# A change to a kernel

A Trainium2 kernel in Tile for eight cores. Each change is traced through the code before it is run; then its result is given, and at the end why.

## The inputs

From the reference program:

~~~python
D_MODEL = 2048
BATCH = 1
SEQ = 256
DEPTH = 1
H_A = 8
KV_A = 2
HPG_A = H_A // KV_A
HD_A = 128
L_CMP = 32
STRIDE_CMP = 16
L_SEL = 64
N_SEL = 8
WIN_A = 512
H_B = 8
KV_B = 2
HPG_B = H_B // KV_B
HD_B = 64
WIN_B = 128
H_C = 4
HD_C = 128
BLK_C = 256
TOPK_C = 3
Q_BLOCK = 128
GATHER_CHUNK = 64
N_GROUPS = 4
EXP_PER_GROUP = 8
N_EXPERTS = N_GROUPS * EXP_PER_GROUP
D_EXPERT = 256
TOPK_EXPERT = 2
LN_EPS = 1e-5
NEG_INF = -1e30
Q_A_W = H_A * HD_A
KV_A_W = 3 * 2 * KV_A * HD_A
GATE_A_W = 3 * H_A
Q_B_W = H_B * HD_B
KV_B_W = KV_B * HD_B
C_W = H_C * HD_C
MERGE_W = 3 * D_MODEL
IN_WIDTHS = (Q_A_W, KV_A_W, GATE_A_W, Q_B_W, KV_B_W, KV_B_W, C_W, C_W, C_W, MERGE_W)
D_IN = sum(IN_WIDTHS)
kernel_name = 'hybrid_nsa_swa_moba_hmoe'
~~~

The reference program's inputs, by name, type and shape, before any split over the cores:

~~~text
x: bfloat16 [1, 256, 2048]
w_in: bfloat16 [1, 2048, 11032]
nsa_cmp_pos: bfloat16 [1, 2, 32, 128]
nsa_cmp_w: bfloat16 [1, 2, 32, 128, 128]
sink_b: bfloat16 [1, 8]
w_br_a: bfloat16 [1, 1024, 2048]
w_br_b: bfloat16 [1, 512, 2048]
w_br_c: bfloat16 [1, 512, 2048]
w_out: bfloat16 [1, 2048, 2048]
ln1_g: bfloat16 [1, 2048]
ln1_b: bfloat16 [1, 2048]
w_group: bfloat16 [1, 2048, 4]
b_group: bfloat16 [1, 4]
w_router: bfloat16 [1, 2048, 32]
b_router: bfloat16 [1, 32]
w_gate: bfloat16 [1, 32, 2048, 256]
w_up: bfloat16 [1, 32, 2048, 256]
w_down: bfloat16 [1, 32, 256, 2048]
ln2_g: bfloat16 [1, 2048]
ln2_b: bfloat16 [1, 2048]
~~~

## The kernel

This version passes the check below. Parts that the changes do not touch are left out, as marked.

~~~python
import contextlib
import numpy as np
import ml_dtypes
from concourse import mybir
import concourse.bass as bass
BF = mybir.dt.bfloat16
F32 = mybir.dt.float32
ACT = mybir.ActivationFunctionType
ALU = mybir.AluOpType
AX = mybir.AxisListType
ds = bass.ds
CORES = ("core_a", "core_b", "hbm")
G8 = [list(range(8))]
ALPHA = 2.0 ** 0.25
EPS = 1e-5
NEG = -1e30
CAP = 64
WBUFS = 12
INF = 4
ENGS = [mybir.EngineType.PE, mybir.EngineType.Activation, mybir.EngineType.DVE, mybir.EngineType.Pool, mybir.EngineType.SP]
def input_shard_spec():
    return {
        "w_br_a": (None, None, CORES),
        "w_br_b": (None, None, CORES),
        "w_br_c": (None, None, CORES),
        "w_out": (None, CORES, None),
        "w_gate": (None, CORES, None, None),
        "w_up": (None, CORES, None, None),
        "w_down": (None, CORES, None, None),
    }
def _rows_table():
    return np.repeat(np.eye(4), 32, 1).astype(np.float32).astype(ml_dtypes.bfloat16)
def _index_table():
    out = np.zeros((8, 16), np.int32)
    out[:, 0] = [1536, 1792, 2048, 2304, 1024, 1280, 768, 3096]
    out[:, 1] = [2584, 2968, 0, 384, 3352, 3736, 4120, 4504]
    out[:, 2] = [2 + 16, 2 + 16, 2 + 16, 3 + 16, 3 + 16, 3 + 16, 12, 13]
    for pid in range(8):
        for r in range(8):
            m3 = 3 if pid in (2, 3) else 0
            out[pid, 3 + r] = ((pid + r // 2) & (3 - m3)) + (m3 & (r % 3))
    return out
# ... lines 43 to 57 left out
def kernel(tc, ins, outs):
    nc = tc.nc
    SYNC = mybir.DependencyInfo(mybir.DependencyClass.Sync, mybir.DependencyReason.DATA)
# ... lines 61 to 63 left out
    with contextlib.ExitStack() as es:
        wp = es.enter_context(tc.sbuf_pool(name="wp", bufs=WBUFS))
        one = es.enter_context(tc.sbuf_pool(name="one", bufs=1))
        psp = es.enter_context(tc.psum_pool(name="psp", bufs=8))
        def bank(name, shape, dt=F32):
            return psp.tile(shape, dt, name=name, tag="bank")
        def wtile(name, shape):
            return wp.tile(shape, BF, name=name, tag="w")
# ... lines 72 to 74 left out
        def wload(out, in_, inflight=3):
            if tiny:
                tload(*tiny.pop(0))
            d = nc.sync.dma_start(out=out, in_=in_)
            if len(stream) >= inflight:
                tc.add_manual_dep(d.ins, stream[-inflight].ins.name, SYNC, reason="pace")
            if hold:
                tc.add_manual_dep(d.ins, hold.pop(), SYNC, reason="exchange first")
            stream.append(d)
            return d
        def sload(out, in_):
            nc.scalar.dma_start(out=out, in_=in_)
        def tload(out, in_):
            nc.sync.dma_start(out=out, in_=in_)
        xn = one.tile([128, 2, 2048], BF, name="xn", tag="N")
        xv = ins["x"][0].rearrange("(c p) d -> p c d", p=128)
        cmr = one.tile([128, 128], F32, name="cmr", tag="mu")
        nc.gpsimd.iota(cmr[:], pattern=[[1, 128]], base=0, channel_multiplier=-1, allow_small_or_imprecise_dtypes=True)
        cb = one.tile([128, 256], BF, name="cb")
        idb, tri = cb[:, 0:128], cb[:, 128:256]
        cmr32 = one.tile([128, 4, 32], F32, name="cmr32")
        nc.gpsimd.iota(cmr32[:], pattern=[[0, 4], [1, 32]], base=0, channel_multiplier=-1, allow_small_or_imprecise_dtypes=True)
        cf = one.tile([128, 256], F32, name="cf")
        idf, blk = cf[:, 0:128], cf[:, 128:256]
        def constants():
            nc.vector.tensor_scalar(idf, cmr[:], 0.0, None, op0=ALU.is_equal)
            c32 = cmr32[:].rearrange("p a b -> p (a b)")
            nc.vector.tensor_scalar(tri, c32, 0.0, None, op0=ALU.is_gt)
            for q in range(4):
                qs = slice(32 * q, 32 * q + 32)
                nc.vector.tensor_scalar(blk[qs], c32[qs], -32.0 * q, 1.0 / 2048, op0=ALU.is_equal, op1=ALU.mult)
# ... lines 106 to 108 left out
        ones = one.tile([128, 128], BF, name="ones")
        nc.gpsimd.memset(ones[:], 0.0)
        nc.gpsimd.memset(ones[0:32], 1.0)
        iot = one.tile([128, CAP, 4], BF, name="iot")
        nc.gpsimd.iota(iot[:], pattern=[[1, CAP], [0, 4]], base=0, channel_multiplier=0, allow_small_or_imprecise_dtypes=True)
        key = one.tile([128, 256], F32, name="key", tag="s3")
        nc.gpsimd.iota(key[:], pattern=[[1, 256]], base=0, channel_multiplier=0, allow_small_or_imprecise_dtypes=True)
        kce = one.tile([128, 15], F32, name="kce")
        nc.gpsimd.iota(kce[:], pattern=[[16, 15]], base=31, channel_multiplier=0, allow_small_or_imprecise_dtypes=True)
        sc = one.tile([128, 12], F32, name="sc")
        class Regs:
            def __init__(self, eng):
                self.pid = eng.partition_id()
                self.made = {}
            def __getattr__(self, k):
                if k not in self.made:
                    sa, pid = nc.s_assert_within, self.pid
                    self.made[k] = {
                        "grp": lambda: sa(pid >> 2, 0, 1),
                        "hlf": lambda: sa(pid >> 1, 0, 3),
                        "par": lambda: sa(pid & 1, 0, 1),
                        "six": lambda: sa((self.hlf + 1) >> 2, 0, 1),
                        "two": lambda: sa((self.hlf + 3) >> 2, 0, 1),
                        "mid": lambda: sa((self.hlf & 1) - self.six, 0, 1),
                        "four": lambda: sa(pid & 3, 0, 3),
                        "third": lambda: sa((pid * 11) >> 5, 0, 2),
                    }[k]()
                return self.made[k]
        rok = sc[:, 5:6]
        def table(eng, pid_, col, lo, hi):
            return eng.value_load(tab_d[ds(pid_, 1), col:col + 1], min_val=lo, max_val=hi)
        rs = Regs(nc.sync)
        pid = rs.pid
        col_a = table(nc.sync, pid, 0, 0, 3096)
        col_b = table(nc.sync, pid, 1, 0, 4504)
        wv = ins["w_in"][0].rearrange("(k p) c -> p k c", p=128)
        wia = wtile("wia", [128, 16, 256])
        for q in range(4):
            wload(wia[:, 4 * q:4 * q + 4], wv[:, 4 * q:4 * q + 4, ds(col_a, 256)], 5)
        lnr = one.tile([4, 4, 512], BF, name="lnr", tag="s7")
        for i, nm in enumerate(("ln1_g", "ln1_b", "ln2_g", "ln2_b")):
            tiny.append((lnr[:, i], ins[nm][0].rearrange("(q f) -> q f", q=4)))
        sel4 = one.tile([4, 128], BF, name="sel4")
        tiny.append((sel4[:], sel4_d[:, :]))
        snk = one.tile([128, 8], BF, name="snk")
        tiny.append((snk[:], ins["sink_b"][0:1, :].partition_broadcast(128)))
        wib = []
        for q in range(2):
            t = wtile(f"wib{q}", [128, 8, 384])
            for hf in range(2):
                kk = 8 * q + 4 * hf
                wload(t[:, 4 * hf:4 * hf + 4], wv[:, kk:kk + 4, ds(col_b, 384)], INF)
            wib.append(t)
        cw = one.tile([128, 2, 4, 128], BF, name="cw", tag="s4")
        for kv in range(2):
            wload(cw[:, kv], ins["nsa_cmp_w"][0, kv].rearrange("l d e -> d l e")[:, ds(pid * 4, 4), :], INF)
        cp8 = one.tile([8, 128], BF, name="cp8")
        for kv in range(2):
            tiny.append((cp8[kv * 4:kv * 4 + 4, :], ins["nsa_cmp_pos"][0, kv][ds(pid * 4, 4), :]))
        wga = one.tile([128, 16, 24], BF, name="wga")
        wload(wga[:], wv[:, :, 2560:2584], INF)
        def wquarter(t, v, n=16):
            for q in range(0, n, 4):
                wload(t[:, q:q + 4], v[:, q:q + 4], INF)
        wmg = []
        def load_mg(i):
            t = wtile(f"wmg{i}", [128, 16, 256])
            for q in range(0, 16, 4):
                wload(t[:, q:q + 4], wv[:, q:q + 4, ds(4888 + i * 2048 + pid * 256, 256)], INF)
            wmg.append(t)
        load_mg(0)
        rb = one.tile([128, 36], BF, name="rb")
        tiny.append((rb[:, 0:4], ins["b_group"][0:1, :].partition_broadcast(128)))
        tiny.append((rb[:, 4:36], ins["b_router"][0:1, :].partition_broadcast(128)))
        load_mg(1)
        load_mg(2)
        wbab = wtile("wbab", [128, 16, 256])
        wba, wbb = wbab[:, 0:8], wbab[0:64, 8:16]
        wquarter(wba, ins["w_br_a"][0].rearrange("(k p) c -> p k c", p=128), 8)
        wload(wbb, ins["w_br_b"][0].rearrange("(k p) c -> p k c", p=64), INF)
        wbc = one.tile([128, 4, 256], BF, name="wbc")
        wload(wbc[:], ins["w_br_c"][0].rearrange("(k p) c -> p k c", p=128), INF)
        wo = wtile("wo", [128, 2, 2048])
        wov = ins["w_out"][0].rearrange("(k p) c -> p k c", p=128)
        for hf in range(4):
            wload(wo[:, hf // 2, hf % 2 * 1024:hf % 2 * 1024 + 1024], wov[:, hf // 2, hf % 2 * 1024:hf % 2 * 1024 + 1024], INF)
        wrf = one.tile([128, 8, 2, 32], BF, name="wrf")
        wload(wrf[:], ins["w_router"][0].rearrange("(c p j) e -> p c j e", p=128, j=2), INF)
        wgf = one.tile([128, 8, 2, 4], BF, name="wgf")
        wload(wgf[:], ins["w_group"][0].rearrange("(c p j) e -> p c j e", p=128, j=2), INF)
        wg, wu, wd = [None] * 4, [None] * 4, [None] * 4
        def after(op, n=INF):
            hold.extend([op.ins.name] * n)
        def load_gu(e):
            for nm, lst in (("w_gate", wg), ("w_up", wu)):
                lst[e] = wtile(f"{nm}{e}", [128, 16, 256])
                for q in range(4):
                    pieces.append((lst[e], ins[nm][0, e].rearrange("(k p) c -> p k c", p=128), 4 * q))
        def load_pieces(n):
            for t, v, q in pieces[:n]:
                wload(t[:, q:q + 4], v[:, q:q + 4], INF)
            del pieces[:n]
        pieces = []
        def load_down():
            for e in range(4):
                wd[e] = wtile(f"wdn{e}", [128, 2, 4, 2, 256])
            for h in range(2):
                for e in range(4):
                    v = ins["w_down"][0, e].rearrange("(k p) (q h c) -> p k q h c", p=128, q=4, h=2)
                    for f in range(2):
                        wload(wd[e][:, f, :, h], v[:, f, :, h], INF)
        load_gu(0)
        load_gu(1)
        load_pieces(12)
        es.enter_context(tc.manual_schedule(engines={mybir.EngineType.PE, mybir.EngineType.Activation,
                                                     mybir.EngineType.DVE, mybir.EngineType.Pool}))
        wrm = one.tile([128, 512], BF, name="wrm", tag="th0")
        nc.vector.memset(wrm[:], 0.0)
        def warm(n, after=None):
            pw_ = bank("pwarm", [128, 512])
            for _ in range(n):
                nc.tensor.matmul(pw_[:], lhsT=wrm[:, 0:128], rhs=wrm[:], start=True, stop=True)
        nc.vector.tensor_scalar(idb, cmr[:], 0.0, None, op0=ALU.is_equal)
        rv, ra, rp = Regs(nc.vector), Regs(nc.scalar), Regs(nc.gpsimd)
        nc.scalar.dma_start(out=sc[:], in_=sc_d[ds(ra.pid, 1), :, :].rearrange("a p f -> p (a f)"))
        zbsel = [None] * 8
        zeng = [nc.vector, nc.scalar, nc.gpsimd] * 3
        early = (0, 2, 3, 5)
        def block_of(r):
            zbsel[r] = table(zeng[r], (rv, ra, rp)[r % 3].pid, 3 + r, 0, 3)
        for r in early:
            block_of(r)
        warm(7)
        rt = Regs(nc.tensor)
        i_qa = table(nc.tensor, rt.pid, 2, 12, 19)
        xT = one.tile([128, 16, 256], BF, name="xT", tag="X")
        for c in range(2):
            for hb in range(2):
                pt = bank("pxt", [128, 8, 128], BF)
                for j in range(8):
                    k = hb * 8 + j
                    nc.tensor.transpose(pt[:, j, :], xn[:, c, k * 128:(k + 1) * 128], idb)
                dst = xT[:, hb * 8:hb * 8 + 8, c * 128:(c + 1) * 128]
                if hb == 0:
                    nc.vector.tensor_copy(dst, pt[:])
                else:
                    nc.scalar.copy(dst, pt[:])
        for k_ in ("grp", "par", "six", "two"):
            getattr(rt, k_)
        bias = one.tile([128, 926], BF, name="bias", tag="s6")
        b_n0, b_n1 = bias[:, 0:128], bias[:, 128:384]
        b_c = [bias[:, 384:399], bias[:, 399:414]]
        b_b1, b_cc = bias[:, 414:670], bias[:, 670:926]
        dist = one.tile([128, 256], F32, name="dist", tag="sg0")
        far = one.tile([128, 256], F32, name="far", tag="sg1")
        def alibi(out, keys, n, t, slope):
            d = dist[:, 0:n]
            nc.vector.tensor_scalar(d, keys, sc[:, t:t + 1], sc[:, slope:slope + 1], op0=ALU.subtract, op1=ALU.mult)
            nc.vector.scalar_tensor_tensor(out, d, NEG, d, op0=ALU.mult, op1=ALU.min)
        def biases():
            alibi(b_n0, key[:, 0:128], 128, 8, 6)
            alibi(b_n1, key[:], 256, 9, 6)
            alibi(b_cc, key[:], 256, 10, 7)
            nc.vector.tensor_scalar(far[:], key[:], sc[:, 8:9], NEG, op0=ALU.is_le, op1=ALU.mult)
            nc.vector.tensor_tensor(b_b1, b_n1, far[:], op=ALU.add)
        biases()
        zs = one.tile([128, 6, 256], BF, name="zs", tag="s5")
        nc.gpsimd.memset(zs[:, 5:6], 0.0)
        zb = one.tile([128, 8, 256], BF, name="zb", tag="zb")
        selx = one.tile([128, 4, 128], BF, name="selx", tag="th1")
        nc.gpsimd.memset(selx[:], 0.0)
        for q in range(4):
            nc.gpsimd.tensor_copy(selx[:, q, 32 * q:32 * q + 32], idb[:, ds(rp.four * 32, 32)])
        om = one.tile([128, 512], BF, name="om")
        onef = one.tile([128, 128], F32, name="onef")
        nc.gpsimd.memset(onef[:], 1.0)
        mhalf = one.tile([128, 1], F32, name="mhalf")
        nc.gpsimd.memset(mhalf[:], -0.5)
        zr = one.tile([128, 24, 256], BF, name="zr", tag="Z")
        zra, zrb = zr[:, 0:16].rearrange("p (r a) t -> p r a t", a=2), zr[:, 16:24]
        cva = one.tile([128, 8, 62], F32, name="cva", tag="s8")
        tg = one.tile([128, 3, 2, 256], BF, name="tg")
        gate_work = [(i, m, q) for i in range(3) for q in range(2) for m in range(2)]
        pgs = {}
        def merge_gates(n):
            for _ in range(n):
                i, m, q = gate_work.pop(0)
                if q == 0:
                    pgs[i, m] = bank("pg", [128, 256])
                for k in range(8 * q, 8 * q + 8):
                    nc.tensor.matmul(pgs[i, m][:], lhsT=wmg[i][:, k, m * 128:(m + 1) * 128], rhs=xT[:, k, :],
                                     start=(k == 0), stop=(k == 15))
                if q == 1:
                    nc.scalar.activation(tg[:, i, m], pgs[i, m][:], ACT.Tanh, scale=0.5)
        def zdyn(b, t0=0, n=256):
            tt = slice(t0, t0 + n) if isinstance(t0, int) else ds(t0, n)
            return zr[:, ds(b, 1), tt].rearrange("p a t -> p (a t)")
        nmx = one.tile([128, 9], F32, name="nmx")
        sm = one.tile([128, 9], F32, name="sm")
        rr = one.tile([128, 9], F32, name="rr")
        widths = [15, 128, 128, 15, 256, 256, 128, 256, 256]
        pb = [one.tile([128, w], BF, name=f"pb{u}") for u, w in enumerate(widths)]
        def pu(u):
            return pb[u][:]
        def logits(ps, b, q, k):
            nc.tensor.matmul(ps, lhsT=idb, rhs=b, start=True, stop=False)
            nc.tensor.matmul(ps, lhsT=q, rhs=k, start=False, stop=True)
        def softmax(u, src):
            nc.scalar.activation(pu(u), src, ACT.Exp, bias=nmx[:, u:u + 1], accum_out=sm[:, u:u + 1])
        def finish(us, gate=None, step=1):
            sl = slice(us[0], us[-1] + 1, step)
            nc.vector.reciprocal(rr[:, sl], sm[:, sl])
            if gate is not None:
                nc.vector.tensor_tensor(rr[:, sl], rr[:, sl], gate, op=ALU.mult)
            for u in us:
                eng = nc.gpsimd if u == 7 else nc.vector
                eng.tensor_scalar(pu(u), pu(u), rr[:, u:u + 1], None, op0=ALU.mult)
        def negmax(sl, src):
            nc.vector.tensor_reduce(nmx[:, sl], src, axis=AX.X, op=ALU.max, negate=True)
        pT = one.tile([128, 11, 128], BF, name="pT", tag="s2")
        tu = [(4, 0), (4, 1), (5, 0), (5, 1), (1, 0), (2, 0), (8, 0), (8, 1), (6, 0), (7, 0), (7, 1)]
        idx = {ub: n for n, ub in enumerate(tu)}
        def transposes(lo, hi, eng):
            pt = bank("ptr", [128, hi - lo, 128], BF)
            for n in range(lo, hi):
                u, kk = tu[n]
                nc.tensor.transpose(pt[:, n - lo, :], pu(u)[:, kk * 128:(kk + 1) * 128], idb)
            eng(pT[:, lo:hi], pt[:])
        with tc.collective(replica_groups=G8, shared_outs=[zr[:], cva[:]], sems=3) as cc:
# ... lines 338 to 360 left out
            lnq = one.tile([128, 4, 512], BF, name="lnq", tag="s8b")
# ... lines 362 to 366 left out
            def own_x(q):
                nc.tensor.matmul(pxo[:], lhsT=selx[:, q], rhs=own[:, q * 512:q * 512 + 512], start=(q == 0), stop=(q == 3))
            own_x(0)
            own_x(1)
            warm(2)
            pcp = bank("pcp", [128, 8], BF)
            nc.tensor.transpose(pcp[:], cp8[:], idb[0:8, 0:8])
            cpT = one.tile([128, 8], BF, name="cpT")
# ... lines 375 to 385 left out
            cvs = one.tile([128, 62], F32, name="cvs")
            nc.vector.tensor_copy(cvs[:], pcv[:].rearrange("p a b -> p (a b)"))
            inc3 = cc.remote_dma_broadcast_einops(cva[:], cvs[:], remote_sem=cc.sems[2], repeat="R p f -> S p R f")
            vn = one.tile([128, 4, 2, 128], BF, name="vn", tag="s3")
# ... lines 390 to 402 left out
            kbt = one.tile([64, 256], BF, name="kbt")
            nc.scalar.copy(kbt[:], pqb[:])
            xres = one.tile([128, 2, 256], F32, name="xres", tag="s1")
# ... lines 406 to 413 left out
            ga = one.tile([128, 2, 24], F32, name="ga")
            nc.scalar.activation(ga[:], pga[:], ACT.Tanh, scale=0.5)
            gs = one.tile([128, 2, 3], F32, name="gs")
            nc.vector.tensor_scalar(gs[:], ga[:, :, ds(rv.pid * 3, 3)], 0.5, 0.5, op0=ALU.mult, op1=ALU.add)
            nc.vector.tensor_tensor(gs[:, 0, 0:1], gs[:, 0, 0:1], rok, op=ALU.mult)
            skf = one.tile([128, 2], F32, name="skf")
# ... lines 420 to 427 left out
            gbf = one.tile([128, 2, 4, 4], F32, name="gbf")
# ... lines 429 to 447 left out
            qb = one.tile([64, 256], BF, name="qb")
# ... lines 449 to 456 left out
        cvr = one.tile([128, 2, 31], F32, name="cvr")
        nc.vector.tensor_reduce(cvr[:].rearrange("p a b -> p (a b)"), cva[:].rearrange("p r f -> p f r"), axis=AX.X, op=ALU.add)
        kvcT = one.tile([128, 2, 15], BF, name="kvcT")
# ... lines 460 to 470 left out
        vcn = one.tile([15, 128], BF, name="vcn")
# ... lines 472 to 482 left out
        pcT = one.tile([15, 2, 128], BF, name="pcT")
# ... lines 484 to 489 left out
        esk = one.tile([128, 2], F32, name="esk")
# ... lines 491 to 510 left out
        oall = one.tile([128, 8, 512], BF, name="oall", tag="R1")
        with tc.collective(replica_groups=G8, shared_outs=[oall[:]], sems=2) as cc:
# ... lines 513 to 525 left out
            gw = one.tile([128, 16, 36], F32, name="gw")
            cpr = one.tile([128, 2, 36], F32, name="cpr")
            bw = one.tile([128, 16, 36], F32, name="bw", tag="s2")
            cc.wait_inc(cc.sems[1], inc2, acquire=[oall[:, :, 0:256]])
            cc.wait_inc(cc.sems[0], inc, acquire=[oall[:, :, 256:512]])
        mg = one.tile([128, 2, 256], BF, name="mg")
        mus = [one.tile([128, 3, 256], F32, name=f"mu{m}", tag=("mu", "zb")[m]) for m in range(2)]
        osh = one.tile([64, 8, 256], BF, name="osh", tag="s7")
# ... lines 534 to 559 left out
            def mms(s2_, a, m):
                for q in range(4):
                    nc.tensor.matmul(pps_[s2_][32 * q:32 * q + 32, a], lhsT=lhs(m, 2 * s2_ + a), rhs=rhs(m, q, h),
                                     start=(m == 0), stop=(m == 1))
# ... lines 564 to 580 left out
        def send_half(cc, ysrc, ydst, h):
            return cc.remote_dma_broadcast_einops(ydst[:, h], ysrc[:, h], remote_sem=cc.sems[h], rearrange="R p S f -> S p R f")
        sq = one.tile([128, 256], F32, name="sq")
        def sum_half(nm, ydst, h):
            pys = bank(nm + "s", [128, 256])
            for r in range(8):
                nc.tensor.matmul(pys[:], lhsT=idb, rhs=ydst[:, h, r], start=(r == 0), stop=(r == 7))
            return pys
        def moment_half(pst, st, h):
            nc.tensor.matmul(pst[:], lhsT=blk, rhs=st[:, h], start=(h == 0), stop=(h == 1))
        def moments(nm, pst):
            nmean = one.tile([128, 1], F32, name=nm + "nmean")
            nc.vector.tensor_scalar(nmean[:], pst[:, 0:1], -1.0, None, op0=ALU.mult)
            var = one.tile([128, 1], F32, name=nm + "var")
            nc.vector.scalar_tensor_tensor(var[:], nmean[:], pst[:, 0:1], pst[:, 1:2], op0=ALU.mult, op1=ALU.add)
            nc.vector.tensor_scalar(var[:], var[:], 0.0, EPS, op0=ALU.max, op1=ALU.add)
            rstd = one.tile([128, 1], F32, name=nm + "rstd")
            nc.gpsimd.tensor_tensor(rstd[:], var[:], mhalf[:], op=ALU.pow)
            return nmean[:], rstd
        y1 = one.tile([128, 2, 8, 256], BF, name="y1", tag="N")
        ya1 = one.tile([128, 2, 8, 256], BF, name="ya1", tag="R2")
        with tc.collective(replica_groups=G8, shared_outs=[ya1[:]], sems=2) as cc:
# ... lines 603 to 606 left out
                incs.append(send_half(cc, y1, ya1, h))
            after(last)
            load_gu(2)
            load_gu(3)
            load_pieces(8)
            for i, t in ((0, gw), (1, bw)):
                nc.vector.tensor_reduce(cpr[:, i], t[:].rearrange("p c e -> p e c"), axis=AX.X, op=ALU.add)
            warm(6)
            pcs = bank("pcs", [128, 72])
            nc.tensor.matmul(pcs[:], lhsT=onef[:], rhs=cpr[:].rearrange("p a b -> p (a b)"), start=True, stop=True)
            csum = one.tile([128, 36], F32, name="csum")
            nc.vector.tensor_copy(csum[:], pcs[:, 0:36])
            crow = one.tile([128, 36], F32, name="crow")
            nc.vector.tensor_tensor(crow[:], pcs[:, 36:72], rb[:], op=ALU.add)
            for h in range(2):
                cc.wait_inc(cc.sems[h], incs[h], acquire=[ya1[:, h]])
        z1 = one.tile([128, 2, 256], F32, name="z1", tag="s3")
        zg = one.tile([128, 2, 256], F32, name="zg", tag="s5")
        zT = one.tile([128, 2, 2, 128], F32, name="zT", tag="s2")
        st1 = one.tile([128, 2, 2], F32, name="st1")
        plg = bank("plg", [128, 36])
        def z_half(h, pys):
            nc.vector.scalar_tensor_tensor(z1[:, h], pys[:], 0.5, xres[:, h], op0=ALU.mult, op1=ALU.add,
                                           accum_out=st1[:, h, 0:1])
            nc.scalar.activation(sq[:], z1[:, h], ACT.Square, accum_out=st1[:, h, 1:2])
            nc.gpsimd.tensor_tensor(zg[:, h], z1[:, h], lnq[:, 0, h * 256:(h + 1) * 256], op=ALU.mult)
        def zt_half(h):
            pzt = bank("pzt", [128, 2, 128])
            zv = z1[:, h].rearrange("p (f j) -> p j f", j=2)
            for j in range(2):
                nc.tensor.transpose(pzt[:, j, :], zv[:, j], idf)
            nc.vector.tensor_copy(zT[:, h], pzt[:])
        def logit_half(h):
            for j in range(2):
                for q in range(4):
                    nc.tensor.matmul(plg[32 * q:32 * q + 32, :], lhsT=zT[:, h, j, 32 * q:32 * q + 32], rhs=gw[:, 4 * q + 2 * h + j, :],
                                     start=(h == 0 and j == 0), stop=(h == 1 and j == 1))
        z_half(0, sum_half("l1", ya1, 0))
        warm(2)
        zt_half(0)
        def bc(ap, n):
            return ap.unsqueeze(len(ap.shape)).to_broadcast(list(ap.shape) + [n])
        def small(nm, w, dt=F32):
            return one.tile([128, w], dt, name=nm)
        x1b = one.tile([128, 2, 256], BF, name="x1b", tag="x1b")
        t1 = one.tile([128, 2, 256], F32, name="t1", tag="s4")
        xall = one.tile([128, 2, 8, 256], BF, name="xall", tag="R1")
        cwr = one.tile([128, 8, 32], BF, name="cwr")
        x1f = one.tile([128, 2, 256], F32, name="x1f", tag="s1")
        with tc.collective(replica_groups=G8, shared_outs=[xall[:], cwr[:]], sems=3) as cc:
            pys = sum_half("l1", ya1, 1)
            logit_half(0)
            pst1 = bank("l1p", [128, 2])
            moment_half(pst1, st1, 0)
            z_half(1, pys)
            zt_half(1)
            moment_half(pst1, st1, 1)
            nmean, rstd = moments("l1", pst1)
            logit_half(1)
            slg = one.tile([128, 36], F32, name="slg")
            nc.scalar.mul(slg[:], plg[:], 2048.0)
            plt = bank("plt", [128, 36])
            nc.tensor.matmul(plt[:], lhsT=blk, rhs=slg[:], start=True, stop=True)
            incs = []
            def centre(h, gain, zg_, t_, nm_, eng=nc.vector):
                eng.scalar_tensor_tensor(t_[:, h], gain[:, h * 256:h * 256 + 256], nm_, zg_[:, h], op0=ALU.mult, op1=ALU.add)
            def shift(eng, h, t_, bias_, rstd_, out_):
                return eng.scalar_tensor_tensor(out_[:, h], t_[:, h], rstd_[:], bias_[:, h * 256:h * 256 + 256], op0=ALU.mult, op1=ALU.add)
            def send_x(h):
                incs.append(cc.remote_dma_broadcast_einops(xall[:, h], x1b[:, h], remote_sem=cc.sems[h], repeat="R p f -> S p R f"))
            centre(0, lnq[:, 0], zg, t1, nmean)
            centre(1, lnq[:, 0], zg, t1, nmean)
            shift(nc.vector, 0, t1, lnq[:, 1], rstd, x1b)
            send_x(0)
            xm = one.tile([128, 256], F32, name="xm", tag="sg0")
            nc.scalar.mul(xm[:], t1[:, 1], rstd[:])
            nc.gpsimd.tensor_tensor(x1b[:, 1], xm[:], lnq[:, 1, 256:512], op=ALU.add)
            send_x(1)
            tl, lg = small("tl", 36), small("lg", 36)
            nc.vector.scalar_tensor_tensor(tl[:], csum[:], nmean, plt[:], op0=ALU.mult, op1=ALU.add)
            nc.vector.scalar_tensor_tensor(lg[:], tl[:], rstd[:], crow[:], op0=ALU.mult, op1=ALU.add)
            ngm = small("ngm", 1)
            nc.vector.tensor_reduce(ngm[:], lg[:, 0:4], axis=AX.X, op=ALU.max, negate=True)
            eg, sge = small("eg", 4), small("sge", 1)
            nc.scalar.activation(eg[:], lg[:, 0:4], ACT.Exp, bias=ngm[:], accum_out=sge[:])
            pen, el = small("pen", 4), small("el", 32)
            nc.vector.tensor_scalar(pen[:], lg[:, 0:4], ngm[:], 0.0, op0=ALU.add, op1=ALU.is_lt)
            nc.vector.scalar_tensor_tensor(el[:].rearrange("p (g e) -> p g e", g=4), bc(pen[:], 8), NEG,
                                           lg[:, 4:36].rearrange("p (g e) -> p g e", g=4), op0=ALU.mult, op1=ALU.add)
            m8 = small("m8", 8)
            nc.vector.max(m8[:], el[:])
            dl, td, rg, w1, w2 = [small(n_, 1) for n_ in ("dl", "td", "rg", "w1", "w2")]
            nc.vector.tensor_tensor(dl[:], m8[:, 1:2], m8[:, 0:1], op=ALU.subtract)
            nc.scalar.activation(td[:], dl[:], ACT.Tanh, scale=0.5)
            nc.vector.reciprocal(rg[:], sge[:])
            nc.vector.tensor_scalar(rg[:], rg[:], 0.25, None, op0=ALU.mult)
            c1, c2 = small("c1", 32), small("c2", 32)
            nc.vector.tensor_scalar(c2[:], el[:], m8[:, 1:2], None, op0=ALU.is_equal)
            nc.vector.tensor_scalar(c1[:], el[:], m8[:, 0:1], None, op0=ALU.is_equal)
            nc.vector.tensor_scalar(w2[:], td[:], rg[:], rg[:], op0=ALU.mult, op1=ALU.add)
            nc.vector.scalar_tensor_tensor(w1[:], rg[:], 2.0, w2[:], op0=ALU.mult, op1=ALU.subtract)
            nc.vector.tensor_scalar(c2[:], c2[:], w2[:], None, op0=ALU.mult)
            cwm = small("cwm", 32, BF)
            last = nc.vector.scalar_tensor_tensor(cwm[:], c1[:], w1[:], c2[:], op0=ALU.mult, op1=ALU.max)
            inc3 = cc.remote_dma_broadcast_einops(cwr[:], cwm[:], remote_sem=cc.sems[2], repeat="R p f -> S p R f")
            after(last)
            load_pieces(12)
            load_down()
            for h in range(2):
                nc.vector.scalar_tensor_tensor(x1f[:, h], t1[:, h], rstd[:], lnq[:, 1, h * 256:h * 256 + 256], op0=ALU.mult, op1=ALU.add)
            for h in range(2):
                cc.wait_inc(cc.sems[h], incs[h], acquire=[xall[:, h]])
            cc.wait_inc(cc.sems[2], inc3, acquire=[cwr[:]])
        warm(15)
        sel = one.tile([128, 8, 4], BF, name="sel")
        nc.vector.tensor_scalar(sel[:], cwr[:, :, ds(rv.pid * 4, 4)], 0.0, None, op0=ALU.is_gt)
        pps = bank("pps", [128, 8, 4])
        nc.tensor.matmul(pps[:], lhsT=tri, rhs=sel[:], start=True, stop=False)
        for s_ in range(7):
            nc.tensor.matmul(pps[:, s_ + 1:], lhsT=ones, rhs=sel[:, s_:s_ + 1].to_broadcast([128, 7 - s_, 4]), start=False, stop=(s_ == 6))
        pos = one.tile([128, 8, 4], F32, name="pos")
        nc.vector.tensor_scalar(pos[:], sel[:], -4096.0, 4096.0, op0=ALU.mult, op1=ALU.add)
        posb = one.tile([128, 8, 4], BF, name="posb")
        nc.vector.tensor_tensor(posb[:], pos[:], pps[:], op=ALU.add)
        cw4 = one.tile([128, 8, 4], BF, name="cw4")
        nc.vector.tensor_copy(cw4[:], cwr[:, :, ds(rv.pid * 4, 4)])
        iot4 = iot[:]
        def slots(posb_):
            gt = one.tile([128, 8, CAP, 4], BF, name="gt", tag="s7")
            for hf in range(2):
                ss = slice(4 * hf, 4 * hf + 4)
                nc.vector.tensor_tensor(gt[:, ss], iot4.unsqueeze(1).to_broadcast([128, 4, CAP, 4]),
                                        posb_[:, ss].unsqueeze(2).to_broadcast([128, 4, CAP, 4]), op=ALU.is_equal)
            gwt = one.tile([32, 8, 4, CAP], BF, name="gwt", tag="zb")
            nc.gpsimd.tensor_tensor(gwt[:].rearrange("p s e c -> p s c e"), gt[0:32],
                                    cw4[0:32].unsqueeze(2).to_broadcast([32, 8, CAP, 4]), op=ALU.mult)
            return gt, gwt
        def gather(gt):
            xg = one.tile([128, 16, 4 * CAP], BF, name="xg", tag="X")
            for h in range(2):
                pxg = [bank(f"pxg{q}", [128, 2, 4 * CAP]) for q in range(4)]
                for j in range(2):
                    for s_ in range(8):
                        for q in range(4):
                            nc.tensor.matmul(pxg[q][:, j], lhsT=xall[32 * q:32 * q + 32, h, s_, j * 128:(j + 1) * 128],
                                             rhs=gt[32 * q:32 * q + 32, s_].rearrange("p c e -> p (c e)"), start=(s_ == 0), stop=(s_ == 7))
                for q in range(4):
                    dst = xg[:, 4 * q + 2 * h:4 * q + 2 * h + 2].rearrange("p k (e c) -> p k e c", e=4)
                    src = pxg[q][:].rearrange("p k (c e) -> p k e c", e=4)
                    if q % 2:
                        nc.scalar.copy(dst, src)
                    else:
                        nc.vector.tensor_copy(dst, src)
            return xg
        gt, gwt = slots(posb)
        pct = bank("pct", [128, 4])
        for s_ in range(8):
            nc.tensor.matmul(pct[:], lhsT=ones, rhs=sel[:, s_], start=(s_ == 0), stop=(s_ == 7))
        most = one.tile([128, 1], F32, name="most")
        nc.vector.tensor_reduce(most[:], pct[:], axis=AX.X, op=ALU.max)
        mosti = one.tile([128, 1], mybir.dt.int32, name="mosti")
        nc.vector.tensor_copy(mosti[:], most[:])
        warm(3)
        xg = gather(gt)
        yg = one.tile([128, 2, 2, 4, 256], BF, name="yg", tag="N")
        aT = one.tile([128, 2, 2, 2 * CAP], BF, name="aT")
        korder = [4 * q + 2 * h + j for h in range(2) for q in range(4) for j in range(2)]
        def gate_up(pr, mid=None):
            pgu = [bank(f"pgu{g}", [128, 256]) for g in range(2)]
            order = [(n, g) for n in range(8) for g in range(2)] + [(n, g) for g in range(2) for n in range(8, 16)]
            for c, (n, g) in enumerate(order):
                if c == 22 and mid:
                    mid()
                for i in range(2):
                    e = 2 * pr + i
                    nc.tensor.matmul(pgu[g][CAP * i:CAP * i + CAP], lhsT=xg[:, korder[n], e * CAP:(e + 1) * CAP],
                                     rhs=(wg, wu)[g][e][:, korder[n]], start=(n == 0), stop=(n == 15))
            th = one.tile([128, 256], F32, name=f"th{pr}", tag=f"th{pr}")
            nc.scalar.activation(th[:], pgu[0][:], ACT.Tanh, scale=0.5)
            sg = one.tile([128, 256], F32, name=f"sg{pr}", tag=f"sg{pr}")
            nc.vector.scalar_tensor_tensor(sg[:], th[:], 1.0, pgu[0][:], op0=ALU.add, op1=ALU.mult)
            a_ = one.tile([128, 256], BF, name=f"a{pr}")
            nc.vector.tensor_tensor(a_[:], sg[:], pgu[1][:], op=ALU.mult)
            return a_
        def act_t(pr, a_):
            pat = bank("pat", [128, 2, 128], BF)
            for f in range(2):
                nc.tensor.transpose(pat[:, f], a_[:, f * 128:f * 128 + 128], idb)
            (nc.scalar.copy if pr else nc.vector.tensor_copy)(aT[:, pr], pat[:])
        def down(pr, h, mid=None):
            dst = yg[:, pr, h]
            for q2 in range(2):
                if q2 and mid:
                    mid()
                pd = bank("pd", [128, 2, 256])
                for a in range(2):
                    for f in range(2):
                        for i in range(2):
                            e = 2 * pr + i
                            nc.tensor.matmul(pd[64 * i:64 * i + 64, a], lhsT=aT[:, pr, f, CAP * i:CAP * i + CAP], rhs=wd[e][:, f, 2 * q2 + a, h],
                                             start=(f == 0), stop=(f == 1))
                if q2 % 2:
                    nc.scalar.copy(dst[:, 2 * q2:2 * q2 + 2], pd[:])
                else:
                    nc.vector.tensor_copy(dst[:, 2 * q2:2 * q2 + 2], pd[:])
        def slots_t(gwt, tag=None):
            pgT = bank("pgT", [128, 2, 8, 32], BF)
            for pr in range(2):
                for s_ in range(8):
                    nc.tensor.transpose(pgT[:, pr, s_, :], gwt[:, s_, 2 * pr:2 * pr + 2, :].rearrange("p e s -> p (e s)"), idb[0:32, 0:32])
            gT = one.tile([128, 2, 8, 32], BF, name="gT", tag=tag or "gT")
            nc.scalar.copy(gT[:], pgT[:])
            return gT
        a0 = gate_up(0)
        a1 = gate_up(1, lambda: act_t(0, a0))
        gT = slots_t(gwt)
        y2 = one.tile([128, 2, 8, 256], BF, name="y2", tag="Z")
        ya2 = one.tile([128, 2, 8, 256], BF, name="ya2", tag="R2")
        def scatter(h):
            partial_half("pyc", y2, h, lambda pr, s_: gT[:, pr, s_, :], lambda pr, q, h: yg[:, pr, h, q], True)
        def overflow(hs):
            with tc.If(nmost > CAP):
                ov = one.tile([128, 4096], BF, name="ov", tag="X")
                yx = ov[0:CAP, 0:2048].rearrange("p (q c) -> p q c", q=4)
                gto = ov[:, 2048:2560].rearrange("p (s c) -> p s c", s=8)
                gwo = ov[0:32, 2560:3072].rearrange("p (s c) -> p s c", s=8)
                gTo = ov[0:CAP, 3072:3104]
                xgo = ov[:, 3328:3584].rearrange("p (q c) -> p q c", q=4)
                ao = ov[0:CAP, 3584:3840]
                aTo = ov[:, 3840:3968].rearrange("p (f c) -> p f c", f=2)
                npx = 4 * (256 // CAP - 1)
                posx = ov[:, 3968:3968 + 8 * npx].rearrange("p (s n) -> p s n", s=8)
                acc = one.tile([CAP, 2, 256], F32, name="acc", tag="s3")
                rgm = one.tile([128, 4], F32, name="rgm", tag="ga")
                nc.vector.tensor_reduce(rgm[:], idb.rearrange("p (q t) -> p q t", q=4), axis=AX.X, op=ALU.add)
                gtm = wtile("ovgt", [128, 8, 4, CAP])
                wgu = wtile("ovgu", [128, 2, 4, 256])
                wdo = wtile("ovd", [128, 2, 512])
                xc = one.tile([128, 8, 128], BF, name="xc", tag="zb")
                tho = one.tile([CAP, 2, 256], F32, name="tho", tag="s5")
                for p in range(256 // CAP - 1):
                    nc.vector.tensor_scalar(posx[:, :, 4 * p:4 * p + 4], posb[:], -float(CAP * (p + 1)), None, op0=ALU.add)
                with tc.For_i(0, nc.s_assert_within(((nmost + (CAP - 1)) >> 6) * 4 - 4, 0, npx)) as n:
                    e = nc.s_assert_within(n & 3, 0, 3)
                    nc.vector.tensor_tensor(gto, iot4[:, :, 0].unsqueeze(1).to_broadcast([128, 8, CAP]),
                                            posx[:, :, ds(n, 1)].to_broadcast([128, 8, CAP]), op=ALU.is_equal)
                    for s_ in range(8):
                        nc.vector.tensor_tensor(gtm[:, s_], gto[:, s_].unsqueeze(1).to_broadcast([128, 4, CAP]),
                                                rgm[:].unsqueeze(2).to_broadcast([128, 4, CAP]), op=ALU.mult)
                    nc.vector.tensor_tensor(gwo, gto[0:32], cw4[0:32, :, ds(e, 1)].to_broadcast([32, 8, CAP]), op=ALU.mult)
                    nc.vector.memset(acc[:], 0.0)
                    with tc.For_i(0, 4) as hj:
                        hh, jj = nc.s_assert_within(hj >> 1, 0, 1), nc.s_assert_within(hj & 1, 0, 1)
                        nc.vector.tensor_copy(xc[:], xall[:, ds(hh, 1), :, ds(jj * 128, 128)].rearrange("p a s f -> p (a s) f"))
                        px = bank("px", [128, 4, CAP])
                        for s_ in range(8):
                            nc.tensor.matmul(px[:], lhsT=xc[:, s_], rhs=gtm[:, s_], start=(s_ == 0), stop=(s_ == 7))
                        nc.vector.tensor_copy(xgo, px[:])
                        for g, nm in enumerate(("w_gate", "w_up")):
                            src = ins[nm][0, ds(e, 1)].rearrange("a (q r) c -> r (a q) c", q=4)
                            nc.sync.dma_start(out=wgu[:, g], in_=src[ds(hj * 128, 128)])
                        pgu = bank("pgu", [CAP, 2, 256])
                        for q in range(4):
                            nc.tensor.matmul(pgu[:], lhsT=xgo[:, q], rhs=wgu[:, :, q], start=(q == 0), stop=(q == 3))
                        nc.vector.tensor_tensor(acc[:], acc[:], pgu[:], op=ALU.add)
                    nc.scalar.activation(tho[:, 0], acc[:, 0], ACT.Tanh, scale=0.5)
                    nc.vector.scalar_tensor_tensor(tho[:, 1], tho[:, 0], 1.0, acc[:, 0], op0=ALU.add, op1=ALU.mult)
                    nc.vector.tensor_tensor(ao, tho[:, 1], acc[:, 1], op=ALU.mult)
                    pao = bank("pao", [128, 2, CAP], BF)
                    for f in range(2):
                        nc.tensor.transpose(pao[:, f], ao[:, 128 * f:128 * f + 128], idb[0:CAP, 0:CAP])
                    nc.scalar.copy(aTo, pao[:])
                    pdo = bank("pdo", [CAP, 512])
                    for q in range(4):
                        src = ins["w_down"][0, ds(e, 1)].rearrange("a (f r) c -> r (a f) c", f=2)
                        nc.sync.dma_start(out=wdo[:], in_=src[:, :, q * 512:q * 512 + 512])
                        for f in range(2):
                            nc.tensor.matmul(pdo[:], lhsT=aTo[:, f], rhs=wdo[:, f], start=(f == 0), stop=(f == 1))
                        nc.scalar.copy(yx[:, q], pdo[:])
                    with tc.For_i(0, 8) as s_:
                        pgo = bank("pgo", [CAP, 32], BF)
                        nc.tensor.transpose(pgo[:], gwo[:, ds(s_, 1)].rearrange("p a c -> p (a c)"), idb[0:32, 0:32])
                        nc.scalar.copy(gTo, pgo[:])
                        pso = bank("pso", [128, 2, 256])
                        for q in range(4):
                            nc.tensor.matmul(pso[32 * q:32 * q + 32], lhsT=gTo, rhs=yx[:, q], start=True, stop=True)
                        dst = y2[:, hs, ds(s_, 1)].rearrange("p h a f -> p h (a f)")
                        nc.vector.tensor_tensor(dst, dst, pso[:, hs], op=ALU.add)
        with tc.collective(replica_groups=G8, shared_outs=[ya2[:]], sems=2) as cc:
            down(0, 0, lambda: act_t(1, a1))
            down(1, 0)
            scatter(0)
            nmost = nc.values_load(mosti[0:1, 0:1], engines=ENGS, min_val=0, max_val=256)
            overflow(slice(0, 1))
            inc = send_half(cc, y2, ya2, 0)
            down(0, 1)
            down(1, 1)
            scatter(1)
            cc.wait_inc(cc.sems[0], inc, acquire=[ya2[:, 0]])
            pys0 = sum_half("l2", ya2, 0)
            overflow(slice(1, 2))
            inc2 = send_half(cc, y2, ya2, 1)
            cc.wait_inc(cc.sems[1], inc2, acquire=[ya2[:, 1]])
        z2 = one.tile([128, 2, 256], F32, name="z2", tag="s3")
        z2g = one.tile([128, 2, 256], F32, name="z2g", tag="s5")
        st2 = one.tile([128, 2, 2], F32, name="st2")
        for h in range(2):
            pys = pys0 if h == 0 else sum_half("l2", ya2, 1)
            nc.vector.scalar_tensor_tensor(z2[:, h], x1f[:, h], ALPHA, pys[:], op0=ALU.mult, op1=ALU.add, accum_out=st2[:, h, 0:1])
            nc.scalar.activation(sq[:], z2[:, h], ACT.Square, accum_out=st2[:, h, 1:2])
            nc.gpsimd.tensor_tensor(z2g[:, h], z2[:, h], lnq[:, 2, h * 256:(h + 1) * 256], op=ALU.mult)
            if h == 0:
                pst2 = bank("l2p", [128, 2])
            moment_half(pst2, st2, h)
        nmean2, rstd2 = moments("l2", pst2)
        ob = one.tile([128, 2, 256], BF, name="ob", tag="x1b")
        t2 = one.tile([128, 2, 256], F32, name="t2", tag="s4")
        oa = one.tile([128, 2, 8, 256], BF, name="oa", tag="R1")
        with tc.collective(replica_groups=G8, shared_outs=[oa[:]], sems=2) as cc:
            incs = []
            for h in range(2):
                centre(h, lnq[:, 2], z2g, t2, nmean2)
            for h in range(2):
                nc.vector.scalar_tensor_tensor(ob[:, h], t2[:, h], rstd2[:], lnq[:, 3, h * 256:h * 256 + 256], op0=ALU.mult, op1=ALU.add)
                incs.append(cc.remote_dma_broadcast_einops(oa[:, h], ob[:, h], remote_sem=cc.sems[h], repeat="R p f -> S p R f"))
            for h in range(2):
                cc.wait_inc(cc.sems[h], incs[h], acquire=[oa[:, h]])
        for h in range(2):
            for q in range(4):
                eng = nc.sync if q % 2 == 0 else nc.scalar
                c0 = q * 512 + h * 256
                eng.dma_start(out=outs[0][0][:, c0:c0 + 256].rearrange("(s t) f -> t s f", s=8), in_=oa[32 * q:32 * q + 32, h])
~~~

## The check

Each version is built for the chip and then run in the instruction-level simulator with its race detector on. The run must end, and the outputs must be finite and agree with the reference within bounds. A version can fail by a data race, a semaphore race, a deadlock, NaN or inf, wrong values, a read of memory that it has not written, or a refusal by the build. The simulator fills memory that was never written with NaN and refuses most reads of bytes that still belong to an earlier tile. Tile gives a tile its slot at its first write; tiles of one tag take their slots in the order in which the code first writes them, while other ready work may be reordered; a deadlock over slots is found when the kernel is built.

## Change 1, to the kernel above

~~~diff
--- before.py
+++ after.py
@@ -219,10 +219,10 @@
                         wload(wd[e][:, f, :, h], v[:, f, :, h], INF)
         load_gu(0)
         load_gu(1)
-        load_pieces(12)
+        load_pieces(13)
         es.enter_context(tc.manual_schedule(engines={mybir.EngineType.PE, mybir.EngineType.Activation,
                                                      mybir.EngineType.DVE, mybir.EngineType.Pool}))
-        wrm = one.tile([128, 512], BF, name="wrm", tag="th0")
+        wrm = one.tile([128, 512], BF, name="wrm")
         nc.vector.memset(wrm[:], 0.0)
         def warm(n, after=None):
             pw_ = bank("pwarm", [128, 512])
@@ -710,7 +710,7 @@
             last = nc.vector.scalar_tensor_tensor(cwm[:], c1[:], w1[:], c2[:], op0=ALU.mult, op1=ALU.max)
             inc3 = cc.remote_dma_broadcast_einops(cwr[:], cwm[:], remote_sem=cc.sems[2], repeat="R p f -> S p R f")
             after(last)
-            load_pieces(12)
+            load_pieces(11)
             load_down()
             for h in range(2):
                 nc.vector.scalar_tensor_tensor(x1f[:, h], t1[:, h], rstd[:], lnq[:, 1, h * 256:h * 256 + 256], op0=ALU.mult, op1=ALU.add)
@@ -904,6 +904,7 @@
             scatter(1)
             cc.wait_inc(cc.sems[0], inc, acquire=[ya2[:, 0]])
             pys0 = sum_half("l2", ya2, 0)
+            warm(4)
             overflow(slice(1, 2))
             inc2 = send_half(cc, y2, ya2, 1)
             cc.wait_inc(cc.sems[1], inc2, acquire=[ya2[:, 1]])
~~~

### Trace

1. Hunks in order.
 - `load_pieces(12)` becomes `load_pieces(13)` before the manual schedule: one more weight DMA on the sync queue, pool `wp`, tag "w".
 - `wrm` loses `tag="th0"` and gets a slot of its own in pool `one`: [128, 512] bf16, 1024 B per partition.
 - The last `load_pieces(12)` becomes `load_pieces(11)`.
 - `warm(4)` is added between `pys0 = sum_half("l2", ya2, 0)` and `overflow(slice(1, 2))`: one more "bank" tile and four matmuls that read `wrm`.

2. Which pieces move? `load_gu(0)` and `load_gu(1)` append 16: w_gate0 0-3, w_up0 4-7, w_gate1 8-11, w_up1 12-15. The first call now takes 0..12, so piece 12, `wu[1][:, 0:4]`, goes early. Three remain, and `load_gu(2)` and `load_gu(3)` make 19. `load_pieces(8)` takes w_up1 q=4,8,12, w_gate2's four and the first of w_up2; 11 are left: three of w_up2, four of w_gate3, four of w_up3. 13+8+11 = 32, equal to 12+8+12. Every quarter is loaded once, before `gate_up` reads it.

3. Does the early write to w_up1 find a slot? First writes of tag "w" run wia, wib0, wib1, wmg0, wmg1, wmg2, wbab, wo, w_gate0, w_up0, w_gate1: eleven. w_up1 is the twelfth, and `WBUFS = 12`. It waits for no release.

4. Does w_up2, now first written in the ya1 block, wait on something that waits on it? w_gate2 and w_up2 are the 13th and 14th and need two released slots. The input and merge weights are consumed by matmuls placed before that block, partly in lines left out. No printed user of those tiles depends on a later weight DMA. The first-write order w_gate2, w_up2, w_gate3, w_up3, wdn0.. is unchanged. No slot cycle appears.

5. Do pacing and holds still balance? The 13th piece adds a dependency on `stream[-4]`, an earlier DMA. `after(last)` pushes four names; the 8 loads pop all four, and the next four are popped within 11 + 16 loads. No hold is left over, and each points at an earlier instruction.

6. Does the extra kilobyte fit? wp: 12 × 8192 = 98304 B. Printed tiles of `one`, by tag maximum rounded to 32 B:
 - N, X, R1, R2: 32768; Z 12288; zb, s7, lnq: 12288; mu, s5, tg: 9216.
 - s1, s3, s4, wbc: 8192; s2 2816; pb 2880; s6 1856; s8 1984.
 - th0, th1, sg0, sg1, om, cf, mg, sq, x1b, wrf, aT, a0+a1, gT: 13312; gw 2304.
 - All remaining small tiles: about 10.0 KB.
 
 That gives about 109.9 KB, so about 208.2 KB with wp, and 209248 B once `wrm` is separate. The Trainium skill (SBUF) puts usable space near 208 KiB, 212992 B, leaving about 3.7 KB. `own` is bound in a left-out line; the sum covers printed tiles only, and nothing printed exceeds the limit.

7. Who owns `wrm` at the new `warm(4)`? th0 is written in `gate_up(0)`, before this read. Under the old tag that read would have reached a replaced tile. With its own name `wrm` is written once by `nc.vector.memset(wrm[:], 0.0)`, and no other printed tile uses that default tag. The bytes are zeros and still live. th0 retains its own 1024 B slot.

8. Can the extra bank starve the tag? `pys0` remains live across the second overflow. Add pwarm and px, pgu, pao, pdo, pgo, pso: eight in all, against `bufs=8`, even if none were reused. The next is pst2, after `scalar_tensor_tensor(z2[:, h], x1f[:, h], ALPHA, pys[:]...)` has read `pys0` at h=0. If pst2 takes that bank, its release is already ahead in DVE order. pys1 follows later. This closes.

9. Are the four matmuls legal? Output [128, 512] fp32 is exactly one 2 KiB bank; operands are bf16 SBUF with K=128, M=128. Each has start=True. The PSUM page says first_mm clears bits over the written bank only; two live tiles have different banks, so `pys0` is untouched. Matmuls complete in program order, so the four overwrites are ordered, and nothing reads them.

10. Neighbours: `warm(4)` sits on PE after `sum_half` and before the `tc.If`; it touches neither y2 nor a semaphore of the collective. `inc2` and its wait are unchanged.

11. Forecast: a pass. The riskiest new access is the late read of `wrm`, closed by `wrm = one.tile([128, 512], BF, name="wrm")`. Residual doubt is the SBUF margin, since some lines are left out.

Verdict before the run: it passes the check (chance of passing: 91 in 100).

### Result

The version passed the check.

## Why change 1 passed

A near version deadlocked:

~~~text
concourse.bass_interp.DeadlockException: Deadlock detected!
Tile th0_1574 (needed by I-1575, InstActivation from kernel.py::785) is waiting for a slot of tag 'th0' (without tag= or offset=, a tile's tag is its name) of pool 'one' (bufs=1); all of that tag's slots are held by wrm_224.
If the tiles on a line above must be live at the same time, raise bufs= for their tag or give some of them another tag.
Core 0, ins I-1577, InstTensorScalarPtr from kernel.py::787 deadlocked waiting for instruction I-1575, InstActivation from kernel.py::785 to complete in instruction I-1577
[cut]
~~~

From that version to this one:

~~~diff
--- before.py
+++ after.py
@@ -223,5 +223,5 @@
         es.enter_context(tc.manual_schedule(engines={mybir.EngineType.PE, mybir.EngineType.Activation,
                                                      mybir.EngineType.DVE, mybir.EngineType.Pool}))
-        wrm = one.tile([128, 512], BF, name="wrm", tag="th0")
+        wrm = one.tile([128, 512], BF, name="wrm")
         nc.vector.memset(wrm[:], 0.0)
         def warm(n, after=None):
~~~

The riskiest place is the late `warm(4)`, whose matmuls read `wrm` after `gate_up`. What keeps it right is `wrm = one.tile([128, 512], BF, name="wrm")`: the tile then has a tag of its own, and nothing printed waits for its slot.

The near version differs in this line alone, with `tag="th0"`. Its message says `th0_1574`, needed by an activation, waits for a slot of tag 'th0' in pool 'one' (bufs=1), held by `wrm_224`. The rule that explains the message: a tile keeps its slot while a use of it is still to come. With `warm(4)` in place, the last use of `wrm` stands after `sum_half("l2", ya2, 0)`.

The rest of the cycle is read from the code. `th` in `gate_up(0)` feeds `sg`, then `a_`, `aT`, `down` and `scatter`. PE is under `manual_schedule`, so `warm(4)` stands behind those matmuls and cannot release `wrm`, while `th` waits for that release. The message's I-1577 waiting for I-1575 fits `sg` waiting for `th`.

In the kernel before the change the shared tag was safe because the last `wrm` read was `warm(3)` before `gather(gt)`, ahead of `gate_up`. Here `load_pieces` 13, 8 and 11 still make 32. A chip run is not run.

The trace in hindsight. The forecast was right. Step 7 decided it, and its line is the true one, but one reason there is false: "Under the old tag that read would have reached a replaced tile". The near run shows that `wrm` would have held the slot and `th0` would have waited for it, a deadlock, not a stale read.

The other counts hold on recounting: 13+8+11 = 32, w_up1 the twelfth of tag "w", eight banks in step 8, and 209248 B over the printed tiles (small ones 10016 B).

Steps 4 and 6 lean on left-out lines, the users of the early weights and `own`. The pass settles both doubts for the build: no slot cycle over tag "w", and the space fits.

To carry over. When a late read is added to a tile that shares a bufs=1 tag, check whether a tile first written in between feeds work ahead of that read on an engine under `manual_schedule`: the old tile holds its slot until its last read, so the two wait on each other. Splitting the tag or raising its bufs= are the two remedies that the message names.
